# A change to a kernel

A Trainium2 kernel in Tile. Each change is traced through the code before it is run; then its result is given, and at the end why.

## The inputs

From the reference program:

~~~python
D_MODEL = 1024
BATCH = 1
SEQ = 1024
DEPTH = 2
N_MIXERS = 2
CONV_EXPAND = 2
CONV_WIDTH = D_MODEL * CONV_EXPAND
CONV_K = 3
HEAD_DIM = 64
HEADS_PER_GROUP = D_MODEL // HEAD_DIM
DILATED_GROUPS = ((128, 1), (512, 4), (2048, 16))
N_GROUPS = len(DILATED_GROUPS)
ATTN_WIDTH = HEADS_PER_GROUP * HEAD_DIM
QKV_COLS = N_GROUPS * 3 * ATTN_WIDTH
BLOCK = 128
N_BUCKETS = 32
MAX_DISTANCE = 2048
EPS = 1e-6
N_CONV_LAYERS = (DEPTH + 1) // 2
N_ATTN_LAYERS = DEPTH // 2
kernel_name = "hybrid_shortconv_dilated_attn_trunk"
_drawn_inputs = setup_inputs
def setup_inputs(seed: int = 0) -> dict:
    key = jax.random.key(seed)
    ks = jax.random.split(key, 12)
    f32 = jnp.float32
    nc, na = N_CONV_LAYERS, N_ATTN_LAYERS
    x = jax.random.normal(ks[0], (BATCH, SEQ, D_MODEL), f32)
    conv_norm = 1.0 + 0.1 * jax.random.normal(ks[1], (nc, D_MODEL), f32)
    conv_w_in = jax.random.normal(ks[2], (nc, D_MODEL, 4 * CONV_WIDTH), f32) * D_MODEL ** -0.5
    conv_w = jax.random.normal(ks[3], (nc, CONV_K, CONV_WIDTH), f32) * CONV_K ** -0.5
    conv_w_out = jax.random.normal(ks[4], (nc, CONV_WIDTH, D_MODEL), f32) * CONV_WIDTH ** -0.5
    attn_norm = 1.0 + 0.1 * jax.random.normal(ks[5], (na, D_MODEL), f32)
    attn_w_in = jax.random.normal(ks[6], (na, D_MODEL, QKV_COLS + ATTN_WIDTH), f32) * D_MODEL ** -0.5
    attn_q_gain = 1.0 + 0.1 * jax.random.normal(ks[7], (na, N_GROUPS, HEAD_DIM), f32)
    attn_k_gain = 1.0 + 0.1 * jax.random.normal(ks[8], (na, N_GROUPS, HEAD_DIM), f32)
    attn_w_out = jax.random.normal(ks[9], (na, ATTN_WIDTH, D_MODEL), f32) * ATTN_WIDTH ** -0.5
    rel_bias = 0.5 * jax.random.normal(ks[10], (N_BUCKETS, N_GROUPS * HEADS_PER_GROUP), f32)
    return {"x": x, "conv_norm": conv_norm, "conv_w_in": conv_w_in, "conv_w": conv_w,
            "conv_w_out": conv_w_out, "attn_norm": attn_norm, "attn_w_in": attn_w_in,
            "attn_q_gain": attn_q_gain, "attn_k_gain": attn_k_gain, "attn_w_out": attn_w_out,
            "rel_bias": rel_bias}
def setup_inputs(seed=0):
    import zlib
    import numpy as np
    out = dict(_drawn_inputs(seed))
    spreads = {}
    factors = {'attn_norm': 4.017, 'attn_q_gain': 8.0, 'attn_k_gain': 8.0}
    for name, (base, spread) in spreads.items():
        noise = np.random.default_rng([zlib.crc32(name.encode()), seed]).standard_normal(out[name].shape)
        drawn = base * np.exp(spread * noise) if base else spread * noise
        out[name] = __import__('jax').numpy.asarray(drawn.astype(out[name].dtype))
    for name, factor in factors.items():
        out[name] = (out[name] * factor).astype(out[name].dtype)
    return out
~~~

## The kernel

This version passes the check below. Parts that the changes do not touch are left out, as marked.

~~~python
import math
from contextlib import ExitStack
import numpy as np
import concourse.bass as bass
import concourse.tile as tile
from concourse import mybir
from concourse._compat import with_exitstack
F32 = mybir.dt.float32
F32R = mybir.dt.float32r
I32 = mybir.dt.int32
AF = mybir.ActivationFunctionType
OP = mybir.AluOpType
AX = mybir.AxisListType
PSUM = bass.MemoryType.PSUM
DRAM = bass.MemoryType.DRAM
P = 128
D = 1024
S = 1024
KT = D // P
HALF = 512
E = 2048
NE = E // P
H = 16
HP = H // 2
G = 3
EPS = 1e-6
NEG = -1.0e30
@with_exitstack
def trunk(ctx: ExitStack, tc: tile.TileContext, a, out):
    nc = tc.nc
    consts = ctx.enter_context(tc.tile_pool(name="consts", bufs=1))
    dram = ctx.enter_context(tc.tile_pool(name="dram", bufs=1, space=DRAM))
    bigp = ctx.enter_context(tc.tile_pool(name="bigp", bufs=1))
    wp = ctx.enter_context(tc.tile_pool(name="wp", bufs=4))
    pp = ctx.enter_context(tc.tile_pool(name="pp", bufs=3, space=PSUM))
    def const(name, shape):
        t = consts.tile(shape, F32, name=name)
        nc.gpsimd.dma_start(t, a[name])
        return t
    def load_w(src, n=1024, parts=1):
        w = {}
        list(load_parts(w, 0, src, parts, n))
        return w[0]
    def load_parts(w, k, src, parts, n=1024):
        lo = wp.tile([P, 1024], F32R, name="wlo", tag="wlo", bufs=3)[:, :n]
        hi = wp.tile([P, 1024], F32R, name="whi", tag="whi", bufs=3)[:, :n]
        raw = wp.tile([P, 1024], F32, name="wraw", tag="wraw", bufs=2)[:, :n]
        w[k] = hi, lo
        for c in range(parts):
            cs = slice(c * n // parts, (c + 1) * n // parts)
            nc.sync.dma_start(raw[:, cs], src[:, cs])
            nc.scalar.activation(hi[:, cs], raw[:, cs], AF.Copy)
            nc.vector.tensor_tensor(lo[:, cs], raw[:, cs], hi[:, cs].bitcast(F32), op=OP.subtract)
            yield
    def rsqrt(pool, src, n, name, y=None):
        if y is None:
            y = pool.tile([P, n], F32, name=name, tag=name)
        t = pool.tile([P, n], F32, name=name + "t", tag=name + "t")
        nc.vector.tensor_scalar(y.bitcast(I32), src.bitcast(I32), -0.5, 1597463007.0, op0=OP.mult, op1=OP.add)
        for _ in range(3):
            nc.vector.tensor_tensor(t, y, y, op=OP.mult)
            nc.vector.scalar_tensor_tensor(t, t, -0.5, src, op0=OP.mult, op1=OP.mult)
            nc.vector.scalar_tensor_tensor(y, t, 1.5, y, op0=OP.add, op1=OP.mult)
        return y
    g1 = consts.tile([P, KT], F32, name="conv_norm")
    nc.sync.dma_start(g1, a["conv_norm"])
    ident = const("ident", [P, P])
    ones = consts.tile([P, 1], F32, name="ones")
    nc.gpsimd.memset(ones, 1.0)
    ms2 = consts.tile([P, 8], F32, name="ms2")
    rtok = consts.tile([P, 24], F32, name="rtok")
    er2 = consts.tile([P, 32], F32, name="er2")
    sqacc = consts.tile([P, S], F32, name="sqacc")
    def mean_square(pool, acc, ps, n, view):
        for j in range(n):
            nc.tensor.matmul(ps[:, j:j + 1], view(acc, j), ones, start=True, stop=True)
    def stats(hf, pool, tmp):
        h4 = slice(4 * hf, 4 * hf + 4)
        ps = pool.tile([P, HALF], F32, name="pp", tag="pp")
        mean_square(tmp, sqacc, ps, 4, lambda t, j: t[:, hf * HALF + j * P:hf * HALF + (j + 1) * P])
        nc.vector.tensor_scalar(ms2[:, h4], ps[:, :4], 1.0 / D, EPS, op0=OP.mult, op1=OP.add)
        rsqrt(tmp, ms2[:, h4], 4, "rt", rtok[:, h4])
    def spread(hf, pool, tmp):
        cs = slice(hf * HALF, hf * HALF + HALF)
        for src in (rtok, ms2):
            pb = pool.tile([P, HALF], F32, name="pp", tag="pp")
            for j in range(4):
                b = hf * 4 + j
                nc.tensor.transpose(pb[:, j * P:(j + 1) * P], src[:, b:b + 1].to_broadcast([P, P]), ident)
            if src is rtok:
                nc.scalar.activation(R1[:, cs], pb, AF.Copy)
                nc.gpsimd.dma_start(rd[hf:hf + 1], R1[0:1, cs])
            else:
                mt = tmp.tile([P, HALF], F32, name="tmp", tag="tmp", bufs=4 if hf else 1)
                mc = mt.rearrange("p (c q) -> p c q", q=32)
                nc.vector.transpose(mc, pb.rearrange("p (c q) -> p c q", q=32))
                nc.vector.tensor_scalar(er2[:, hf * 16:(hf + 1) * 16], mc[:, :, 0], 8.0 * EPS, None, op0=OP.mult)
        if hf == 1:
            for n in range(2):
                nc.gpsimd.dma_start(rtok[:, 8:16].rearrange("p (c n) -> p n c", n=2)[:, n],
                                    rd[n].rearrange("(s c) -> s c", c=4))
            nc.gpsimd.dma_start(rtok[:, 16:24], rd.rearrange("n (s c) -> (n s) c", c=8))
    R1 = sqacc
    bigs = ExitStack()
    big = bigs.enter_context(tc.tile_pool(name="big", bufs=1))
    h = big.tile([P, KT, 2, S], F32R, name="h", tag="big")
    y0 = big.tile([P, 2, HALF], F32R, name="y0", tag="y0")
    y32 = bigp.tile([P, NE, S], F32, name="y32", tag="big")
    x1d = dram.tile([KT, P, S], F32, name="x1d")
    vecd = dram.tile([G, H, 512], F32, name="vecd")
    sk0 = dram.tile([H, P * 385], F32, name="sk0")
    sk1 = dram.tile([H, P * 385], F32, name="sk1")
    sk2 = dram.tile([H, P * 257], F32, name="sk2")
    szd = dram.tile([HP, P, S], F32, name="szd")
    yd = dram.tile([HP, P, S], F32, name="yd")
    od = dram.tile([HP, S, 2, 132], F32, name="od")
    rd = dram.tile([2, HALF], F32, name="rd")
    with tc.tile_pool(name="rp", bufs=1) as rp, tc.tile_pool(name="cps", bufs=4, space=PSUM) as cps, \
            tc.tile_pool(name="cst", bufs=1, space=PSUM) as cst:
        W = {}
        R = rp.tile([P, S], F32, name="R")
        R2 = rp.tile([P, S], F32, name="R2")
        def load_x(hf):
            cs = slice(hf * HALF, hf * HALF + HALF)
            for kt in range(KT):
                xt = y32[:, 8 + kt, cs]
                if hf == kt == 0:
# ... lines 128 to 130 left out
                hi, lo = h[:, kt, 0, cs], h[:, kt, 1, cs]
                nc.scalar.activation(hi, xt, AF.Copy, scale=g1[:, kt:kt + 1])
                nc.vector.scalar_tensor_tensor(lo, xt, g1[:, kt:kt + 1], hi.bitcast(F32), op0=OP.mult,
                                               op1=OP.subtract)
                if hf == kt == 0:
                    list(w0)
        def squares(hf, k0, k1):
            cs = slice(hf * HALF, hf * HALF + HALF)
            for kt in range(k0, k1):
                if kt == 0:
                    nc.scalar.activation(sqacc[:, cs], y32[:, 8, cs], AF.Square)
                    continue
                sq = y32[:, kt, cs]
                nc.scalar.activation(sq, y32[:, 8 + kt, cs], AF.Square)
                nc.gpsimd.tensor_tensor(sqacc[:, cs], sqacc[:, cs], sq, op=OP.add)
        rts = {}
        def row_stats(hf):
            cs = slice(hf * HALF, hf * HALF + HALF)
            ps = cst.tile([P, HALF], F32, name="st", tag="st")
            mean_square(cp, sqacc, ps, 4, lambda t, j: t[:, hf * HALF + j * P:hf * HALF + (j + 1) * P])
            ms = cp.tile([P, 4], F32, name="ms", tag="ms")
            nc.vector.tensor_scalar(ms, ps[:, :4], 1.0 / D, EPS, op0=OP.mult, op1=OP.add)
            rts[hf] = rsqrt(cp, ms, 4, "rt")
        def row_spread(hf):
            cs = slice(hf * HALF, hf * HALF + HALF)
            rt = rts[hf]
            pb = cst.tile([P, HALF], F32, name="st", tag="st")
            for j in range(4):
                nc.tensor.transpose(pb[:, j * P:(j + 1) * P], rt[:, j:j + 1].to_broadcast([P, P]), ident)
            nc.scalar.activation(R[:, cs], pb, AF.Copy)
            nc.scalar.activation(R2[:, cs], R[:, cs], AF.Square)
        cw = const("conv_w", [P, NE, 3])
        g2 = const("attn_norm", [P, KT])
        def tables(vp, v):
            if v == 0:
                nc.gpsimd.dma_start(rel[:32], a["rel_bias"])
                nc.gpsimd.memset(rel[32:33], NEG)
            oh = vp.tile([33, 512], F32, name="oh", tag="oh", bufs=1)
            nc.gpsimd.dma_start(oh, a["onehot"][v])
            pv = cst.tile([P, HALF], F32, name="st", tag="st")
            nc.tensor.matmul(pv[:H], rel[:, v * H:(v + 1) * H], oh, start=True, stop=True)
            vs = vp.tile([H, 512], F32, name="vs", tag="vs", bufs=1)
            nc.scalar.activation(vs, pv[:H], AF.Copy)
            nc.gpsimd.dma_start(vecd[v], vs)
        def skew(v, h0):
            sk, w = ((sk0, 384), (sk1, 384), (sk2, 256))[v]
            nc.gpsimd.dma_start(sk[h0:h0 + 4].rearrange("h (i m) -> i h m", m=w + 1)[:, :, :w],
                                vecd[v, h0:h0 + 4][None, :, :w].to_broadcast([P, 4, w]))
        with tc.tile_pool(name="cp", bufs=2) as cp:
            rel = cp.tile([33, G * H], F32, name="rel", tag="rel", bufs=1)
            for e in range(NE):
# ... lines 182 to 186 left out
                vb = cp.tile([P, 2 + S], F32, name="vb", tag="vb")
# ... lines 188 to 190 left out
                def unit(k, hf):
                    evac(k, hf, products(k, hf))
                def products(k, hf, pool=cps):
                    cs = slice(hf * HALF, hf * HALF + HALF)
                    if k not in W:
                        W[k] = load_w(a["conv_w_in"][e, k])
                    whi, wlo = W[k]
                    ps = pool.tile([P, HALF], F32, name="pp", tag="pp")
                    for kt in range(KT):
                        ws = slice(kt * P, kt * P + P)
                        nc.tensor.matmul(ps, whi[:, ws], h[:, kt, 0, cs], start=(kt == 0), stop=False)
                        nc.tensor.matmul(ps, whi[:, ws], h[:, kt, 1, cs], start=False, stop=False)
                        nc.tensor.matmul(ps, wlo[:, ws], h[:, kt, 0, cs], start=False, stop=(kt == KT - 1))
                    return ps
                def evac(k, hf, ps):
                    cs = slice(hf * HALF, hf * HALF + HALF)
                    if k == 0:
                        us[hf] = cp.tile([P, HALF], F32, name="us", tag="us")
# ... lines 209 to 211 left out
                    elif k == 2:
                        zs = cp.tile([P, HALF], F32, name="zs", tag="zs")
                        nc.vector.tensor_tensor(zs, ps, R[:, cs], op=OP.mult)
                        sz[hf] = cp.tile([P, HALF], F32, name="sz", tag="sz")
                        nc.scalar.activation(sz[hf], zs, AF.Silu)
                        nc.gpsimd.tensor_tensor(sz[hf], sz[hf], R[:, cs], op=OP.mult)
                    else:
                        t = cp.tile([P, HALF], F32, name="t", tag="t")
# ... lines 220 to 258 left out
    yhl = big.tile([P, NE, 2, HALF], F32R, name="yhl", tag="big")
    with tc.tile_pool(name="op", bufs=3) as op, \
            tc.tile_pool(name="x1p", bufs=10) as x1p:
        x1t = {}
        h1 = None
        def halves(hf, kt):
            return (y0[:, 0], y0[:, 1]) if hf == kt == 0 else (yhl[:, kt, 0], yhl[:, kt, 1])
        def split(hf):
            cs = slice(hf * HALF, hf * HALF + HALF)
            for kt in range(NE):
                hi, lo = halves(hf, kt)
                nc.scalar.activation(hi, y32[:, kt, cs], AF.Copy)
                nc.vector.tensor_tensor(lo, y32[:, kt, cs], hi.bitcast(F32), op=OP.subtract)
        def make_h1(hf, dt):
            cs = slice(hf * HALF, hf * HALF + HALF)
            hi, lo = h1[:, dt, 0, cs], h1[:, dt, 1, cs]
            nc.scalar.activation(hi, x1t[hf, dt], AF.Copy, scale=g2[:, dt:dt + 1])
            nc.vector.scalar_tensor_tensor(lo, x1t[hf, dt], g2[:, dt:dt + 1], hi.bitcast(F32), op0=OP.mult,
                                           op1=OP.subtract)
        for hf in range(2):
            cs = slice(hf * HALF, hf * HALF + HALF)
            split(hf)
            if hf == 1:
                h1 = bigp.tile([P, KT, 2, S], F32R, name="h1", tag="big")
                for dt in range(KT):
                    make_h1(0, dt)
            for dt in range(KT):
                xt = op.tile([P, HALF], F32, name="xr", tag="xr")
                nc.gpsimd.dma_start(xt, a["x"][hf, dt])
                ps = pp.tile([P, HALF], F32, name="pp", tag="pp")
# ... lines 289 to 297 left out
                x1 = x1p.tile([P, HALF], F32, name="x1", tag="x1")
# ... lines 299 to 303 left out
                else:
                    sq = op.tile([P, HALF], F32, name="sq", tag="sq", bufs=2)
# ... lines 306 to 316 left out
    with tc.tile_pool(name="opp", bufs=2, space=PSUM) as opp, tc.tile_pool(name="ptp", bufs=1, space=PSUM) as ptp, \
            tc.tile_pool(name="sp", bufs=2, space=PSUM) as sp, \
            tc.tile_pool(name="ap", bufs=2) as ap, tc.tile_pool(name="sm", bufs=2) as sm, \
            tc.manual_schedule(engines={mybir.EngineType.PE}):
        def temp(shape):
            t = ap.tile(shape, F32, name="tmp", tag="tmp", bufs=4)
            return t
        def raw_tile():
            t = ap.tile([P, HALF], F32, name="raw", tag="raw", bufs=4)
            return t
        def qk_tile(dt):
            t = ap.tile([P, S], dt, name="qk", tag="qk", bufs=10)
            return t
        def blk(t, g, b):
            if g == 0:
                return t[:, b * P:(b + 1) * P]
            if g == 1:
                return t.rearrange("p (n s c) -> p c n s", n=2, c=4)[:, b // 2, b % 2]
            return t.rearrange("p (i r) -> p r i", r=8)[:, b]
        items = []
        marks = {}
        y2 = {}
        def item(load=None):
            it = {"load": load, "thunks": [], "w": None}
            items.append(it)
            return it
        def project(it, load, hfs, done):
            it = item(load) if it is None else it
            def kt_step(hf, kt):
                cs = slice(hf * HALF, hf * HALF + HALF)
                whi, wlo = it["w"]
                if kt == 0:
                    it["ps"] = pp.tile([P, HALF], F32, name="pp", tag="pp")
                ps = it["ps"]
                ws = slice(kt * P, kt * P + P)
                nc.tensor.matmul(ps, whi[:, ws], h1[:, kt, 0, cs], start=(kt == 0), stop=False)
                nc.tensor.matmul(ps, whi[:, ws], h1[:, kt, 1, cs], start=False, stop=False)
                nc.tensor.matmul(ps, wlo[:, ws], h1[:, kt, 0, cs], start=False, stop=(kt == KT - 1))
                if kt == KT - 1:
                    done(hf, ps)
            for hf in hfs:
                for kt in range(KT):
                    it["thunks"].append((0.645, lambda hf=hf, kt=kt: kt_step(hf, kt)))
        def proj_z(hp):
            def done(hf, ps):
                cs = slice(hf * HALF, hf * HALF + HALF)
                zs = temp([P, HALF])
                nc.vector.tensor_tensor(zs, ps, R1[:, cs], op=OP.mult)
                nc.scalar.activation(zs, zs, AF.Silu)
                nc.gpsimd.dma_start(szd[hp, :, cs], zs)
            project(None, lambda: load_w(a["wz"][hp]), (0, 1), done)
        QK = {}
        def proj_qk(hp, g):
            u = {}
            def done(which):
                def f(hf, ps):
                    if "st" not in u:
                        u["st"] = sm.tile([P, 2, 32], F32, name="st", tag="st")
                    raw = raw_tile()
                    u[which, hf] = raw
                    nc.scalar.activation(raw, ps, AF.Copy, scale=gain[:, g, which:which + 1])
                    sq = temp([P, HALF])
                    nc.scalar.activation(sq, ps, AF.Square)
                    nc.vector.tensor_reduce(out=u["st"][:, which, hf * 16:(hf + 1) * 16],
                                            in_=sq.rearrange("p (c q) -> p c q", q=32), op=OP.add, axis=AX.X,
                                            apply_transpose=True)
                return f
            for which in range(2):
                project(None, lambda which=which: load_w(a["wqk"][hp, g, which]), (0, 1), done(which))
            def norm():
                pst = pp.tile([P, HALF], F32, name="pp", tag="pp")
                nc.tensor.matmul(pst[:, :64], swap, u["st"].rearrange("p w c -> p (w c)"), start=True, stop=True)
                ag = sm.tile([P, 2, 32], F32, name="ag", tag="ag")
                nc.vector.scalar_tensor_tensor(ag, pst[:, :64].rearrange("p (w c) -> p w c", w=2), 8.0 / 64,
                                               er2[:, None, :].to_broadcast([P, 2, 32]), op0=OP.mult, op1=OP.add)
                u["ri"] = rsqrt(sm, ag.rearrange("p w c -> p (w c)"), 64, "ri")
                QK[hp, g] = [qk_tile(F32) for _ in range(2)] if g == 2 else [qk_tile(F32R) for _ in range(5)]
            def scale(which, hf):
                lo, up = slice(0, 64), slice(64, 128)
                t = QK[hp, g]
                cs = slice(hf * HALF, hf * HALF + HALF)
                raw = u[which, hf]
                rb = temp([P, HALF])
                nc.vector.transpose(rb.rearrange("p (c q) -> p c q", q=32),
                                    u["ri"][:, which * 32 + hf * 16:which * 32 + (hf + 1) * 16, None]
                                    .to_broadcast([P, 16, 32]))
                if g == 2:
                    nc.gpsimd.tensor_tensor(t[which][:, cs], raw, rb, op=OP.mult)
                    return
                q0, q1, ql, k0, k1 = t
                q0f, q1f, k0f, k1f = (x.bitcast(F32) for x in (q0, q1, k0, k1))
                nc.vector.tensor_tensor(raw, raw, rb, op=OP.mult)
                if which == 0:
                    nc.scalar.activation(q0[lo, cs], raw[lo], AF.Copy)
                    nc.scalar.activation(q0[up, cs], raw[lo], AF.Copy)
                    nc.scalar.activation(q1[lo, cs], raw[up], AF.Copy)
                    nc.scalar.activation(q1[up, cs], raw[up], AF.Copy)
                    nc.gpsimd.tensor_tensor(ql[lo, cs], raw[lo], q0f[lo, cs], op=OP.subtract)
                    nc.gpsimd.tensor_tensor(ql[up, cs], raw[up], q1f[up, cs], op=OP.subtract)
                else:
                    nc.scalar.activation(k0[lo, cs], raw[lo], AF.Copy)
                    nc.scalar.activation(k1[up, cs], raw[up], AF.Copy)
                    nc.vector.tensor_tensor(k0[up, cs], raw[lo], k0f[lo, cs], op=OP.subtract)
                    nc.vector.tensor_tensor(k1[lo, cs], raw[up], k1f[up, cs], op=OP.subtract)
            return [norm] + [lambda w=w, hf=hf: scale(w, hf) for hf in range(2) for w in range(2)]
        VS = {}
        def proj_v(quad, g):
            it = item(lambda: (load_w(a["wv"][quad, g, 0]), load_w(a["wv"][quad, g, 1])))
            wide = {}
            def step(b, kt):
                if (quad, g) not in VS:
                    VS[quad, g] = ap.tile([P, 8, 256], F32, name="V", tag="V")
                V = VS[quad, g]
                if b % 2 == 0 and kt == 0:
                    wide["ps"] = pp.tile([P, 2, 256], F32, name="pp", tag="pp")
                ps = wide["ps"][:, b % 2]
                whi, wlo = it["w"][kt // 4]
                ws = slice((kt % 4) * 256, (kt % 4) * 256 + 256)
                hs, hl = blk(h1[:, kt, 0], g, b), blk(h1[:, kt, 1], g, b)
                nc.tensor.matmul(ps, hs, whi[:, ws], start=(kt == 0), stop=False)
                nc.tensor.matmul(ps, hs, wlo[:, ws], start=False, stop=False)
                nc.tensor.matmul(ps, hl, whi[:, ws], start=False, stop=(kt == KT - 1))
                if kt == KT - 1 and b % 2:
                    for j in (b - 1, b):
                        nc.scalar.activation(V[:, j], wide["ps"][:, j % 2], AF.Copy,
                                             scale=rtok[:, 8 * g + j:8 * g + j + 1])
            for b in range(8):
                for kt in range(KT):
                    it["thunks"].append((0.325, lambda b=b, kt=kt: step(b, kt)))
        flip = [0]
        def copy(dst, src):
            flip[0] += 1
            if flip[0] % 2:
                nc.vector.tensor_copy(dst, src)
            else:
                nc.scalar.activation(dst, src, AF.Copy)
        def attention(hp, g):
            u = {}
            quad = hp // 2
            lo, up = slice(0, 64), slice(64, 128)
            def prefetch():
                bt = []
                n = 128 if g == 2 else 256
                sk, w = ((sk0, 384), (sk1, 384), (sk2, 256))[g]
                for s in range(2):
                    b0 = ap.tile([P, 256], F32, name="bt", tag="bt", bufs=4)
                    nc.gpsimd.dma_start(b0[:, :n], sk[2 * hp + s, 127:127 + P * w]
                                        .rearrange("(i m) -> i m", m=w)[:, :n])
                    bt.append(b0)
                u["bt"] = bt
            def begin():
                if g == 2:
                    u["or"] = ap.tile([P, 8, 2, 132], F32, name="or", tag="or", bufs=1)
                    nc.gpsimd.dma_start(u["or"], od[hp].rearrange("(i r) g e -> i r g e", r=8))
                    u["sz"] = ap.tile([P, S], F32, name="sz", tag="sz")
                    nc.gpsimd.dma_start(u["sz"], szd[hp])
                u["nl"] = sm.tile([P, 8, 4], F32, name="nl", tag="nl", bufs=3)
            def nml(j, s):
                return u["nl"][:, j, s:s + 1], u["nl"][:, j, 2 + s:3 + s]
            def make(s, js, po_new, po_last, first):
                st = {}
                hs = lo if s == 0 else up
                def A():
                    if first:
                        begin()
                    t = QK[hp, g]
                    ps = sp.tile([P, 4, P], F32, name="ps", tag="ps")
                    xs = ap.tile([P, 4, P], F32, name="xs", tag="xs")
                    st["xs"] = xs
                    st["c"] = []
                    todo = []
                    for n, j in enumerate(js):
                        if g == 2:
                            nc.tensor.matmul(ps[:, n], blk(t[0], 2, j)[hs], blk(t[1], 2, j)[hs], start=True, stop=True)
                            x0, nk, vb = n, 1, [j]
                            bias = u["bt"][s][:, 0:128]
                        else:
                            alone = j == 0 if g == 0 else j % 2 == 0
                            x0, nk = 2 * n, 1 if alone else 2
                            vb = [j] if alone else [j - 1, j]
                            bias = u["bt"][s][:, 128:256] if alone else u["bt"][s]
                            ql, q, k = t[2], t[s], t[3 + s]
                            if g == 0:
                                kv = k[:, 0:256] if alone else k[:, (j - 1) * P:(j + 1) * P]
                            else:
                                kv = k.rearrange("p (m c) -> p c m", c=4)[:, j // 2]
                            out_ = ps[:, x0:x0 + 2]
                            nc.tensor.matmul(out_, blk(q, g, j), kv, start=True, stop=False)
                            nc.tensor.matmul(out_, blk(ql, g, j)[hs], kv[hs], start=False, stop=True)
                        st["c"] += [(x0 + i, j, vb[i], i == 0, i == nk - 1) for i in range(nk)]
                        todo.append((x0, nk, j, bias))
                    for x0, nk, j, bias in todo:
                        nm, L = nml(j, s)
                        x = xs[:, x0:x0 + nk].rearrange("p a b -> p (a b)")
                        nc.vector.tensor_tensor_reduce(out=x, in0=ps[:, x0:x0 + nk].rearrange("p a b -> p (a b)"),
                                                       in1=bias, op0=OP.add, op1=OP.min, scale=-1.0, scalar=3e38,
                                                       accum_out=nm)
                        nc.scalar.activation(x, x, AF.Exp, bias=nm, scale=-1.0, accum_out=L)
                def B():
                    pt = ptp.tile([P, 4, P], F32, name="pt", tag="pt")
                    n = len(st["c"])
                    for i, c in enumerate(st["c"]):
                        nc.tensor.transpose(pt[:, i], st["xs"][:, c[0]], ident)
                    pts = ap.tile([P, 4, P], F32, name="pts", tag="pts")
                    copy(pts[:, :n], pt[:, :n])
                    st["pts"] = pts
                def C():
                    if po_new:
                        u["po"] = opp.tile([P, 4, P], F32, name="po", tag="po")
                    po = u["po"]
                    V = VS[quad, g]
                    c0 = (hp % 2) * 128 + 64 * s
                    for i, (x, j, vb, f, l) in enumerate(st["c"]):
                        nc.tensor.matmul(po[:, j % 4, 64 * s:64 * s + 64], st["pts"][:, i], V[:, vb, c0:c0 + 64],
                                         start=f, stop=l)
                    if po_last:
                        finish(js[-1] // 4)
                return [A, B, C]
            def finish(q):
                if g < 2:
                    ow = ap.tile([P, 4, 132], F32, name="ow", tag="ow", bufs=1)
                    copy(ow[:, :, 0:128], u["po"])
                    nc.gpsimd.tensor_copy(ow[:, :, 128:132], u["nl"][:, 4 * q:4 * q + 4])
                    if g == 0:
                        nc.gpsimd.dma_start(od[hp, :, 0].rearrange("(b t) e -> t b e", b=8)[:, 4 * q:4 * q + 4], ow)
                    else:
                        for c in range(2):
                            nc.gpsimd.dma_start(od[hp, :, 1].rearrange("(n s c) e -> s c n e", n=2, c=4)[:, 2 * q + c],
                                                ow[:, 2 * c:2 * c + 2])
                    return
                r4 = slice(4 * q, 4 * q + 4)
                po, or_, nm, L = u["po"], u["or"], u["nl"][:, :, 0:2], u["nl"][:, :, 2:4]
                f = sm.tile([P, 4, 3, 2], F32, name="f", tag="f")
                den = sm.tile([P, 4, 3, 2], F32, name="den", tag="den")
                mx = sm.tile([P, 4, 1, 2], F32, name="mx", tag="mx")
# ... lines 552 to 556 left out
                nc.scalar.activation(f, f, AF.Exp)
                nc.vector.tensor_tensor(den[:, :, 0:2], f[:, :, 0:2], or_[:, r4, :, 130:132], op=OP.mult)
                nc.vector.tensor_tensor(den[:, :, 2], f[:, :, 2], L[:, r4], op=OP.mult)
                nc.vector.tensor_tensor(den[:, :, 0], den[:, :, 0], den[:, :, 1], op=OP.add)
                nc.vector.tensor_tensor(mx[:, :, 0], den[:, :, 0], den[:, :, 2], op=OP.add)
                nc.vector.reciprocal(mx, mx)
                nc.vector.tensor_tensor(f, f, mx.to_broadcast([P, 4, 3, 2]), op=OP.mult)
                oa, ob, oc = temp([P, 4, 2, 64]), temp([P, 4, 2, 64]), temp([P, 4, 2, 64])
                def weigh(eng, o, i, w):
                    eng.tensor_tensor(o, i, f[:, :, w, :, None].to_broadcast([P, 4, 2, 64]), op=OP.mult)
# ... lines 567 to 572 left out
            def D(q):
                pt = ptp.tile([P, 4, P], F32, name="pt", tag="pt")
                for rr in range(4):
                    nc.tensor.transpose(pt[:, rr], u["oa", q][:, rr].rearrange("p s e -> p (s e)"), ident)
                yv = u["sz"].rearrange("p (i r) -> p r i", r=8)[:, 4 * q:4 * q + 4]
                nc.vector.tensor_tensor(yv, pt, yv, op=OP.mult)
                if q == 1:
                    if hp < 6:
                        nc.gpsimd.dma_start(yd[hp], u["sz"])
                    else:
                        split_y(hp, u["sz"])
            steps = []
            for q in range(2):
                for s in range(2):
                    for js in ([[4 * q, 4 * q + 1, 4 * q + 2, 4 * q + 3]] if g == 2 else
                               [[4 * q, 4 * q + 1], [4 * q + 2, 4 * q + 3]]):
                        first = not steps
                        po_new = s == 0 and js[0] == 4 * q
                        po_last = s == 1 and js[-1] == 4 * q + 3
                        steps.append(make(s, js, po_new, po_last, first))
                        if g == 2 and po_last:
                            steps[-1] += [lambda: None, lambda q=q: D(q)]
            return steps, prefetch
        units = []
        for quad in range(4):
            for g in range(G):
                for hp in (2 * quad, 2 * quad + 1):
                    units.append((hp, g))
        def place(th, fs, gap):
            for i, f in enumerate(fs):
                th.insert((5, 7, 10, 13, 16)[i] * gap + i, (0.15 if i == 0 else 0.0, f))
        pending = None
        for n, (hp, g) in enumerate(units):
            norm = proj_qk(hp, g)
            if pending is not None:
                place(items[pending[0]]["thunks"], pending[1], 1 if pending[2] else 2)
            pending = (len(items), norm, hp % 2 == 1)
            if hp % 2 == 0:
                proj_v(hp // 2, g)
            if n == 0:
                items[1]["thunks"].insert(4, (1.0, lambda: stats(1, pp, sm)))
                items[2]["thunks"].insert(4, (1.0, lambda: spread(1, pp, ap)))
                for i in range(HP):
                    proj_z(i)
            marks[hp, g] = len(items)
        def load_y(kt):
            t = qk_tile(F32)
            nc.sync.dma_start(t, yd[kt])
            return t
        def split_y(kt, src, hfs=(0, 1)):
            if kt in y2:
                pass
            elif kt < 2:
                y2[kt] = [qk_tile(F32R), qk_tile(F32R)]
            else:
                if "t" not in y2:
                    y2["t"] = bigp.tile([P, KT, 2, S], F32R, name="y2", tag="big")
                y2[kt] = [y2["t"][:, kt, 0], y2["t"][:, kt, 1]]
            hi, lo = y2[kt]
            for hf in hfs:
                cs = slice(hf * HALF, hf * HALF + HALF)
                nc.scalar.activation(hi[:, cs], src[:, cs], AF.Copy)
                nc.vector.tensor_tensor(lo[:, cs], src[:, cs], hi[:, cs].bitcast(F32), op=OP.subtract)
        def early():
            y2["raw"] = [load_y(0), load_y(1)]
            split_y(0, y2["raw"][0])
            split_y(1, y2["raw"][1])
            y2["raw"] += [load_y(2), load_y(3)]
        def late(hf):
            if hf == 0:
                y2["raw"] += [load_y(4), load_y(5)]
            for kt in range(2, 6):
                split_y(kt, y2["raw"][kt], (hf,))
        part = {}
        def out1(dt):
            it = item(lambda: load_w(a["wo1"][dt], 768))
            def step(hf, kt):
                cs = slice(hf * HALF, hf * HALF + HALF)
                if hf == 0 and kt == 0:
                    if dt < 6:
                        part[dt] = qk_tile(F32)
                    else:
                        if dt == 6:
                            part["t"] = ap.tile([P, 2, S], F32, name="V", tag="V")
                        part[dt] = part["t"][:, dt - 6]
                    nc.gpsimd.dma_start(part[dt], x1d[dt])
                whi, wlo = it["w"]
                if kt == 0:
                    it["ps", hf] = pp.tile([P, HALF], F32, name="pp", tag="pp")
                ps = it["ps", hf]
                ws = slice(kt * P, kt * P + P)
                hi, lo = y2[kt]
                nc.tensor.matmul(ps, whi[:, ws], hi[:, cs], start=(kt == 0), stop=False)
                nc.tensor.matmul(ps, whi[:, ws], lo[:, cs], start=False, stop=False)
                nc.tensor.matmul(ps, wlo[:, ws], hi[:, cs], start=False, stop=(kt == 5))
                if kt == 5:
                    nc.vector.tensor_tensor(part[dt][:, cs], ps, part[dt][:, cs], op=OP.add)
            for hf in range(2):
                for kt in range(6):
                    it["thunks"].append((0.645, lambda hf=hf, kt=kt: step(hf, kt)))
        tail = len(items)
        for dt in range(KT):
            out1(dt)
        items[tail - 1]["thunks"].insert(8, (0.0, early))
        wait = (1.5, lambda: None)
        norm = [(0.0, fn) for fn in pending[1]]
        first = items[tail]["thunks"]
        first[:] = ([(0.0, lambda: late(0))] + first[0:2] + first[6:8] + [norm[0], wait, norm[1], norm[2]] + first[2:4] +
                    [norm[3], norm[4]] + first[4:6] + [(0.0, lambda: late(1)), wait] + first[8:])
        flat = []
        ends = {}
        for n, it in enumerate(items):
            if n == 0:
                flat.append((0, lambda it=it: it.update(w=it["load"]())))
            if n + 1 < len(items) and items[n + 1]["load"]:
                flat.append((0, lambda nx=items[n + 1]: nx.update(w=nx["load"]())))
            flat += it["thunks"]
            for k, v in marks.items():
                if v == n:
                    ends[k] = sum(c for c, _ in flat)
        pos = [0, 0.0]
        def fill(to):
            while pos[0] < len(flat) and pos[1] < to:
                c, f = flat[pos[0]]
                f()
                pos[0] += 1
                pos[1] += c
        LEAD = 14.0
        LAST = 15.0
        steps = []
        begins = {}
        AHEAD = 2
        ORDER = ((0, 0.0), (1, 0.6), (2, 0.8), (4, 0.9))
        for n, un in enumerate(units):
            st, begin = attention(*un)
            begins[max(0, len(steps) - AHEAD)] = begin
            t0 = ends[un] + LEAD
            t1 = ends[units[n + 1]] + LEAD if n + 1 < len(units) else t0 + LAST
            for i, x in enumerate(st):
                steps.append((t0 + (t1 - t0) * i / len(st), (t1 - t0) / len(st), x))
        t0, dt = steps[-1][:2]
        steps += [(t0 + dt * (i + 1), dt, []) for i in range(4)]
        for k in range(len(steps)):
            if k in begins:
                begins[k]()
# ... lines 718 to 724 left out
        for dt in range(KT):
            ws = slice(dt * P, dt * P + P)
            for hf in range(2):
                cs = slice(hf * HALF, hf * HALF + HALF)
                ps = pp.tile([P, HALF], F32, name="pp", tag="pp")
# ... lines 730 to 736 left out
def t5_bucket(dist):
    d = np.maximum(dist, 1).astype(np.float32)
    large = 16 + (np.log(d / np.float32(16)) / np.float32(math.log(2048 / 16)) * np.float32(16)).astype(np.int32)
    return np.where(dist < 16, dist, np.minimum(large, 31))
def onehots():
    oh = np.zeros((G, 33, 512), np.float32)
    m = np.arange(512)
    n = 127 - m
    for v, (step, dil, ok) in enumerate([
            (255 - m, 1, m < 383),
            (255 - m, 4, m < 383),
            (n // 2, 16, (m < 255) & (n % 2 == 0))]):
        ok = ok & (step >= 0) & (step <= 128)
        row = np.where(ok, t5_bucket(np.clip(step, 0, 128) * dil), 32)
        oh[v, row, m] = 1.0
    return oh
def blocks(w, kt, n):
    k, c = w.shape
    return np.ascontiguousarray(w.reshape(k // (kt * P), kt, P, c // n, n).transpose(3, 0, 2, 1, 4)
                                .reshape(c // n, k // (kt * P), P, kt * n))
def kernel(x, conv_norm, conv_w_in, conv_w, conv_w_out, attn_norm, attn_w_in, attn_q_gain, attn_k_gain, attn_w_out,
           rel_bias):
# ... lines 759 to 761 left out
    xT = np.asarray(x)[0].T
    wi = np.asarray(conv_w_in)[0].reshape(D, 4, NE, P)
    aw = np.asarray(attn_w_in)[0]
    qkv = aw[:, :G * 3 * D].reshape(D, G, 3, D)
    sw = np.zeros((P, P), np.float32)
    for p in range(P):
        sw[p, (p // 64) * 64 + p % 32] = 1.0
        sw[p, (p // 64) * 64 + 32 + p % 32] = 1.0
    arrays = {
        "x": f(xT.reshape(KT, P, 2, HALF).transpose(2, 0, 1, 3)),
        "conv_norm": f(np.asarray(conv_norm)[0].reshape(KT, P).T),
        "attn_norm": f(np.asarray(attn_norm)[0].reshape(KT, P).T),
        "conv_w_in": f(wi[:, [2, 1, 3, 0]].reshape(KT, P, 4, NE, P).transpose(3, 2, 1, 0, 4).reshape(NE, 4, P, D)),
        "conv_w": f(np.asarray(conv_w)[0].reshape(3, NE, P).transpose(2, 1, 0)),
        "conv_w_out": blocks(np.asarray(conv_w_out)[0], 8, P),
        "wqk": f(qkv[:, :, 0:2].reshape(KT, P, G, 2, HP, P).transpose(4, 2, 3, 1, 0, 5).reshape(HP, G, 2, P, D)),
        "wv": f(qkv[:, :, 2].reshape(2, 4, P, G, 4, 256).transpose(4, 3, 0, 2, 1, 5).reshape(4, G, 2, P, D)),
        "wz": blocks(aw[:, G * 3 * D:], 8, P)[:, 0],
        "wo1": blocks(np.asarray(attn_w_out)[0, :768], 6, P)[:, 0],
        "wo2": f(np.asarray(attn_w_out)[0, 768:].reshape(2, P, D)),
        "gain": f(np.tile(np.stack([np.asarray(attn_q_gain)[0], np.asarray(attn_k_gain)[0]], 1), (1, 1, 2))
                  .transpose(2, 0, 1)),
        "rel_bias": f(np.asarray(rel_bias)),
        "onehot": onehots(),
        "ident": np.eye(P, dtype=np.float32),
        "swap": sw,
    }
    nc = bacc.Bacc("TRN2", target_bir_lowering=False, num_devices=1)
    args = {n: nc.dram_tensor(f"in_{n}", v.shape, mybir.dt.from_np(v.dtype), kind="ExternalInput").ap()
            for n, v in arrays.items()}
    o = nc.dram_tensor("out_x", (KT, P, S), F32, kind="ExternalOutput").ap()
    with tile.TileContext(nc, schedule_with_timeline_sim=True) as tc:
        trunk(tc, args, o)
    r = run_bass_kernel_spmd(nc, [{f"in_{n}": v for n, v in arrays.items()}], core_ids=[0])
    return f(r.results[0]["out_x"].reshape(D, S).T).reshape(1, S, D)
~~~

## The check

Each version is built for the chip and then run in the instruction-level simulator with its race detector on. The run must end, and the outputs must be finite and agree with the reference within bounds. A version can fail by a data race, a semaphore race, a deadlock, NaN or inf, wrong values, a read of memory that it has not written, or a refusal by the build. The simulator fills memory that was never written with NaN and refuses most reads of bytes that still belong to an earlier tile. Tile gives a tile its slot at its first write; tiles of one tag take their slots in the order in which the code first writes them, while other ready work may be reordered; a deadlock over slots is found when the kernel is built.

## Change 1, to the kernel above

~~~diff
--- before.py
+++ after.py
@@ -68,7 +68,7 @@
     ones = consts.tile([P, 1], F32, name="ones")
     nc.gpsimd.memset(ones, 1.0)
     ms2 = consts.tile([P, 8], F32, name="ms2")
-    rtok = consts.tile([P, 24], F32, name="rtok")
+    rtok = consts.tile([P, 8], F32, name="rtok")
     er2 = consts.tile([P, 32], F32, name="er2")
     sqacc = consts.tile([P, S], F32, name="sqacc")
     def mean_square(pool, acc, ps, n, view):
@@ -89,17 +89,11 @@
                 nc.tensor.transpose(pb[:, j * P:(j + 1) * P], src[:, b:b + 1].to_broadcast([P, P]), ident)
             if src is rtok:
                 nc.scalar.activation(R1[:, cs], pb, AF.Copy)
-                nc.gpsimd.dma_start(rd[hf:hf + 1], R1[0:1, cs])
             else:
                 mt = tmp.tile([P, HALF], F32, name="tmp", tag="tmp", bufs=4 if hf else 1)
                 mc = mt.rearrange("p (c q) -> p c q", q=32)
                 nc.vector.transpose(mc, pb.rearrange("p (c q) -> p c q", q=32))
                 nc.vector.tensor_scalar(er2[:, hf * 16:(hf + 1) * 16], mc[:, :, 0], 8.0 * EPS, None, op0=OP.mult)
-        if hf == 1:
-            for n in range(2):
-                nc.gpsimd.dma_start(rtok[:, 8:16].rearrange("p (c n) -> p n c", n=2)[:, n],
-                                    rd[n].rearrange("(s c) -> s c", c=4))
-            nc.gpsimd.dma_start(rtok[:, 16:24], rd.rearrange("n (s c) -> (n s) c", c=8))
     R1 = sqacc
     bigs = ExitStack()
     big = bigs.enter_context(tc.tile_pool(name="big", bufs=1))
@@ -114,7 +108,6 @@
     szd = dram.tile([HP, P, S], F32, name="szd")
     yd = dram.tile([HP, P, S], F32, name="yd")
     od = dram.tile([HP, S, 2, 132], F32, name="od")
-    rd = dram.tile([2, HALF], F32, name="rd")
     with tc.tile_pool(name="rp", bufs=1) as rp, tc.tile_pool(name="cps", bufs=4, space=PSUM) as cps, \
             tc.tile_pool(name="cst", bufs=1, space=PSUM) as cst:
         W = {}
@@ -420,29 +413,22 @@
                     nc.vector.tensor_tensor(k1[lo, cs], raw[up], k1f[up, cs], op=OP.subtract)
             return [norm] + [lambda w=w, hf=hf: scale(w, hf) for hf in range(2) for w in range(2)]
         VS = {}
-        def proj_v(quad, g):
-            it = item(lambda: (load_w(a["wv"][quad, g, 0]), load_w(a["wv"][quad, g, 1])))
-            wide = {}
-            def step(b, kt):
-                if (quad, g) not in VS:
-                    VS[quad, g] = ap.tile([P, 8, 256], F32, name="V", tag="V")
-                V = VS[quad, g]
-                if b % 2 == 0 and kt == 0:
-                    wide["ps"] = pp.tile([P, 2, 256], F32, name="pp", tag="pp")
-                ps = wide["ps"][:, b % 2]
-                whi, wlo = it["w"][kt // 4]
-                ws = slice((kt % 4) * 256, (kt % 4) * 256 + 256)
-                hs, hl = blk(h1[:, kt, 0], g, b), blk(h1[:, kt, 1], g, b)
-                nc.tensor.matmul(ps, hs, whi[:, ws], start=(kt == 0), stop=False)
-                nc.tensor.matmul(ps, hs, wlo[:, ws], start=False, stop=False)
-                nc.tensor.matmul(ps, hl, whi[:, ws], start=False, stop=(kt == KT - 1))
-                if kt == KT - 1 and b % 2:
-                    for j in (b - 1, b):
-                        nc.scalar.activation(V[:, j], wide["ps"][:, j % 2], AF.Copy,
-                                             scale=rtok[:, 8 * g + j:8 * g + j + 1])
-            for b in range(8):
-                for kt in range(KT):
-                    it["thunks"].append((0.325, lambda b=b, kt=kt: step(b, kt)))
+        def proj_v(hp, g):
+            vt = []
+            def done(hf, ps):
+                if hf == 0:
+                    vt.append(ap.tile([P, S], F32, name="vt", tag="vt", bufs=2))
+                cs = slice(hf * HALF, hf * HALF + HALF)
+                nc.vector.tensor_tensor(vt[0][:, cs], ps, R1[:, cs], op=OP.mult)
+            project(None, lambda: load_w(a["wv"][hp, g]), (0, 1), done)
+            def turn(q):
+                if q == 0:
+                    VS[hp, g] = ap.tile([P, 8, P], F32, name="V", tag="V", bufs=2)
+                pv = pp.tile([P, 4, P], F32, name="pp", tag="pp")
+                for i in range(4):
+                    nc.tensor.transpose(pv[:, i], blk(vt[0], g, 4 * q + i), ident)
+                copy(VS[hp, g][:, 4 * q:4 * q + 4], pv)
+            return [lambda q=q: turn(q) for q in range(2)]
         flip = [0]
         def copy(dst, src):
             flip[0] += 1
@@ -452,7 +438,6 @@
                 nc.scalar.activation(dst, src, AF.Copy)
         def attention(hp, g):
             u = {}
-            quad = hp // 2
             lo, up = slice(0, 64), slice(64, 128)
             def prefetch():
                 bt = []
@@ -524,8 +509,8 @@
                     if po_new:
                         u["po"] = opp.tile([P, 4, P], F32, name="po", tag="po")
                     po = u["po"]
-                    V = VS[quad, g]
-                    c0 = (hp % 2) * 128 + 64 * s
+                    V = VS[hp, g]
+                    c0 = 64 * s
                     for i, (x, j, vb, f, l) in enumerate(st["c"]):
                         nc.tensor.matmul(po[:, j % 4, 64 * s:64 * s + 64], st["pts"][:, i], V[:, vb, c0:c0 + 64],
                                          start=f, stop=l)
@@ -598,23 +583,19 @@
             for g in range(G):
                 for hp in (2 * quad, 2 * quad + 1):
                     units.append((hp, g))
-        def place(th, fs, gap):
-            for i, f in enumerate(fs):
-                th.insert((5, 7, 10, 13, 16)[i] * gap + i, (0.15 if i == 0 else 0.0, f))
-        pending = None
+        turns = []
         for n, (hp, g) in enumerate(units):
             norm = proj_qk(hp, g)
-            if pending is not None:
-                place(items[pending[0]]["thunks"], pending[1], 1 if pending[2] else 2)
-            pending = (len(items), norm, hp % 2 == 1)
-            if hp % 2 == 0:
-                proj_v(hp // 2, g)
+            turns.append((len(items) + 1, proj_v(hp, g)))
+            th = items[-1]["thunks"]
+            for i, f in enumerate(norm):
+                th.insert((5, 7, 10, 13, 16)[i] + i, (0.15 if i == 0 else 0.0, f))
             if n == 0:
                 items[1]["thunks"].insert(4, (1.0, lambda: stats(1, pp, sm)))
                 items[2]["thunks"].insert(4, (1.0, lambda: spread(1, pp, ap)))
                 for i in range(HP):
                     proj_z(i)
-            marks[hp, g] = len(items)
+            marks[hp, g] = turns[-1][0]
         def load_y(kt):
             t = qk_tile(F32)
             nc.sync.dma_start(t, yd[kt])
@@ -652,9 +633,7 @@
                     if dt < 6:
                         part[dt] = qk_tile(F32)
                     else:
-                        if dt == 6:
-                            part["t"] = ap.tile([P, 2, S], F32, name="V", tag="V")
-                        part[dt] = part["t"][:, dt - 6]
+                        part[dt] = ap.tile([P, S], F32, name="V", tag="V", bufs=2)
                     nc.gpsimd.dma_start(part[dt], x1d[dt])
                 whi, wlo = it["w"]
                 if kt == 0:
@@ -675,10 +654,13 @@
             out1(dt)
         items[tail - 1]["thunks"].insert(8, (0.0, early))
         wait = (1.5, lambda: None)
-        norm = [(0.0, fn) for fn in pending[1]]
+        for at, (t0, t1) in turns[:-1]:
+            items[at]["thunks"].insert(4, (0.5, t0))
+            items[at]["thunks"].insert(10, (0.5, t1))
+        t0, t1 = ((0.5, fn) for fn in turns[-1][1])
         first = items[tail]["thunks"]
-        first[:] = ([(0.0, lambda: late(0))] + first[0:2] + first[6:8] + [norm[0], wait, norm[1], norm[2]] + first[2:4] +
-                    [norm[3], norm[4]] + first[4:6] + [(0.0, lambda: late(1)), wait] + first[8:])
+        first[:] = ([(0.0, lambda: late(0))] + first[0:2] + first[6:8] + [t0] + first[2:4] + [t1] +
+                    first[4:6] + [(0.0, lambda: late(1)), wait] + first[8:])
         flat = []
         ends = {}
         for n, it in enumerate(items):
@@ -775,7 +757,7 @@
         "conv_w": f(np.asarray(conv_w)[0].reshape(3, NE, P).transpose(2, 1, 0)),
         "conv_w_out": blocks(np.asarray(conv_w_out)[0], 8, P),
         "wqk": f(qkv[:, :, 0:2].reshape(KT, P, G, 2, HP, P).transpose(4, 2, 3, 1, 0, 5).reshape(HP, G, 2, P, D)),
-        "wv": f(qkv[:, :, 2].reshape(2, 4, P, G, 4, 256).transpose(4, 3, 0, 2, 1, 5).reshape(4, G, 2, P, D)),
+        "wv": f(qkv[:, :, 2].reshape(KT, P, G, HP, P).transpose(3, 2, 1, 0, 4).reshape(HP, G, P, D)),
         "wz": blocks(aw[:, G * 3 * D:], 8, P)[:, 0],
         "wo1": blocks(np.asarray(attn_w_out)[0, :768], 6, P)[:, 0],
         "wo2": f(np.asarray(attn_w_out)[0, 768:].reshape(2, P, D)),
~~~

### Trace

1. Hunks in the diff's order.
- `rtok` shrinks from [P, 24] to [P, 8] in `consts`.
- `spread` loses the `rd` store and the three gathers into `rtok[:, 8:24]`. DRAM tile `rd` goes.
- `proj_v(hp, g)` becomes an ordinary `project` plus `done` into a new tag "vt" ([P, S], bufs=2). `turn(q)` transposes through a `pp` tile into tag "V", now [P, 8, P], bufs=2.
- `attention` and `C` read `VS[hp, g]` at `c0 = 64 * s`.
- The unit loop drops `place`, puts the norm thunks in the V item, and keeps `turns`. `marks` becomes `turns[-1][0]`.
- `part[6]` and `part[7]` each take a "V" tile.
- The turns are inserted into later items, and `first` of the tail gets t0 and t1.
- The host layout of `wv` changes.

2. `rtok` and `rd`. Is there a reader of columns 8 to 23 left? The printed reader was the old `proj_v`, which is removed with its writers. `stats` writes `rtok[:, h4]` with h4 at 0:4 or 4:8, and `spread` reads b = 0..7. All fit in 8 columns.

3. `wv` layout. The reshape (KT, P, G, HP, P) with transpose (3, 2, 1, 0, 4) gives (HP, G, P, KT, P), then (HP, G, P, 1024). `load_w(a["wv"][hp, g])` takes [P, 1024], and `whi[:, ws]` is the 128 V columns of k-tile kt. Head s of the pair has columns 64s to 64s+63, which agrees with `c0`. Old columns were quad*256 + (hp%2)*128, which equals hp*128.

4. V values. `ps` is [V column, token], and `R1` holds the token's scale on every partition, so `vt` is scaled V transposed. `blk(vt[0], g, b)` selects the same 128 tokens as `blk(h1[:, kt, 0], g, b)` did, so the transpose has token rows and V columns. Input, identity and output are F32 and the four outputs fill one 2 KiB bank. Values agree.

5. R1 in the first unit. Is the second half written before `done(1)`? Item 2 is the first V item. `spread(1)` is inserted at 4 and `done(1)` runs at its last projection thunk. `norm`, inserted at 5, is pushed to 6, after `er2` is written. Closed for hf=1; the call for hf=0 is in lines left out, and the old `proj_z` already needed it.

6. Space. Old "V" was 2 x 8 KiB. New "V" is 2 x 4 KiB and "vt" 2 x 4 KiB, the same sum. No growth.

7. Indices. `turns.append((len(items) + 1, proj_v(hp, g)))` takes the length first, so unit 0 gets 3, an existing `proj_z` item later. Later units get the next unit's first item, and the last gets `tail`. The norm insertions land at 5, 8, 12, 16, 20 in a list that is 20 long at the last one. In range.

8. "qk" slots (10; five per unit for g < 2). Costs per middle unit: 48 x 0.645 + 0.15 + 1.0 = 32.11. Norm of unit n+2 comes at about ends[n+1] + 13.5. The last A of a g < 2 unit n is at ends[n+1] + 14 - 4 = +10, so it is traced earlier. Closed.

9. "V" slots, middle units. V(n+2) needs the slot of V(n), released by the last C of unit n. Steps have B, C and D at lags 1, 2 and 4 by `ORDER`, fractions 0.6, 0.8 and 0.9 (the loop body using them is left out). So the last C of unit n is placed at ends[n+1] + 14 + 1.8 dt, dt being that of unit n+1. With n+1 at g=2, dt is about 8 and this is +28.4. `turn(0)` of unit n+2 is at +23.4. So its copy is traced before the C that frees its slot. Does this stall PE, whose order is manual? In that qk item hf0's `ps` is one `pp` slot, pv0 the second, hf1's `ps` the third. pv1 at index 10 can take hf0's slot, because hf0 ended at index 8 and its `done` reads `ps` only in ScalarE work, which may be scheduled past the waiting copy. PE then reaches C. This place closes if that ready work is reordered.

10. The tail, unit 23 (hp 7, g=2). `first` is now
`[late(0)] + first[0:2] + first[6:8] + [t0] + first[2:4] + [t1] + first[4:6] + [late(1), wait] + first[8:]`.
`first[0:2]` opens hf0's `pp` tile at kt=0, and `first[6:8]` opens hf1's. Neither can be released before its kt=5, which comes after t1. With `bufs=3` on `pp`, one slot remains. t0 takes it for pv0. t1 then executes `pv = pp.tile([P, 4, P], ...)`, a fourth tile, so pv0 must have been released first.

11. Is four allocations with one open already seen? In the passing item 2, a V tile is open while `spread(1)` takes two and norm one, so a freed slot can be reused out of rotation. The question in the tail is therefore only whether pv0 can be freed before t1's transposes.

12. pv0 is freed by `copy(VS[hp, g][:, 4 * q:4 * q + 4], pv)`. For q=0 this is the first write of V(23), and it needs a "V" slot of two. V(22) is in use by the unit 22 attention, and V(21) until the last C of unit 21. When is that C?
- ends[22] is the end of the first qk item of unit 23.
- From there: second qk item 10.32, V item 10.32 + 0.15 = 10.47, out1(0) 7.74 + 1.0 + 1.5 = 10.24. So ends[23] = ends[22] + 31.03, and unit 22, with four steps, has dt = 7.76.
- Last C of unit 21: 14 + 7.76 + 0.8 x 7.76 = +27.97.
- t0: 10.32 + 10.47 + 4 x 0.645 = +23.37.
- t1: 23.37 + 0.5 + 2 x 0.645 = +25.16.
So `fill` issues t1 before that C.

13. PE order is fixed by `tc.manual_schedule(engines={mybir.EngineType.PE})`. PE meets t1's transposes, waiting for a `pp` slot. Two slots are held by hf0 and hf1, whose remaining matmuls follow t1 on PE. The third is held by pv0, whose copy waits for V(21), whose last reader is a C matmul also behind t1 on PE. Reordering VectorE or ScalarE helps none of the three. The cycle closes: t1 -> pv0's copy -> V(21) -> C of unit 21 -> t1.

14. Does the unseen loop matter? `ORDER` has four pairs and four padding steps follow, which fits the largest lag of 4. Escape would need that C before +25.16, and even the 0.6 point of the step is at 21.76 + 4.66 = +26.42. The old tail put only `norm[0]` there, one `pp` tile whose reader needed no "V" slot.

15. The remaining change: `part[6]` and `part[7]` take "V" slots after V(22) and V(23), later than the cycle. No value, layout or space fault was found. The slot cycle at the tail follows on every schedule that keeps PE's order, and the build is where it would be found. The forecast is a deadlock.

Verdict before the run: it deadlocks (chance of passing: 8 in 100).

### Result

The version deadlocked.

~~~text
DeadlockException: Deadlock detected!
Tile wraw_16425 (needed by I-16426, InstDMACopy from kernel.py::51) is waiting for a slot of tag 'wraw' (without tag= or offset=, a tile's tag is its name) of pool 'wp' (bufs=2); all of that tag's slots are held by wraw_16198, wraw_16298.
Tile whi_16197 (needed by I-16200, InstActivation from kernel.py::52) is waiting for a slot of tag 'whi' (without tag= or offset=, a tile's tag is its name) of pool 'wp' (bufs=3); all of that tag's slots are held by whi_15848, whi_15994, whi_16123.
Tile V_16042 (needed by I-16048, InstActivation from kernel.py::438) is waiting for a slot of tag 'V' (without tag= or offset=, a tile's tag is its name) of pool 'ap' (bufs=2); all of that tag's slots are held by V_15210, V_15614.
Tile pp_16055 (needed by I-16056, InstMatmult from kernel.py::429) is waiting for a slot of tag 'pp' (without tag= or offset=, a tile's tag is its name) of pool 'pp' (bufs=3); all of that tag's slots are held by pp_16014, pp_16035, pp_16043.
Tile qk_16202 (needed by I-16203, InstDMACopy from kernel.py::637) is waiting for a slot of tag 'qk' (without tag= or offset=, a tile's tag is its name) of pool 'ap' (bufs=10); all of that tag's slots are held by qk_15490, qk_15491, qk_15894, qk_15895, qk_15925, qk_15926, qk_15931, qk_15932, qk_16012, qk_16128.
If the tiles on a line above must be live at the same time, raise bufs= for their tag or give some of them another tag.
  line 775, in kernel: with tile.TileContext(nc, schedule_with_timeline_sim=True) as tc:
~~~

## Trying a fix

Steps 12 and 13 found it: `V_16042` waits on `V_15210` and `V_15614`, while `pp_16055` waits on `pp_16014`, `pp_16035` and `pp_16043`. Both turns must follow unit 21's last `C`; moving them behind the item's matmuls also closes both `out1` accumulators first, without another buffer.

~~~diff
--- before.py
+++ after.py
@@ -660,6 +660,6 @@
         t0, t1 = ((0.5, fn) for fn in turns[-1][1])
         first = items[tail]["thunks"]
-        first[:] = ([(0.0, lambda: late(0))] + first[0:2] + first[6:8] + [t0] + first[2:4] + [t1] +
-                    first[4:6] + [(0.0, lambda: late(1)), wait] + first[8:])
+        first[:] = ([(0.0, lambda: late(0))] + first[0:2] + first[6:8] + first[2:6] +
+                    [(0.0, lambda: late(1)), wait] + first[8:] + [t0, t1])
         flat = []
         ends = {}
~~~

`t0` moves from +23.37 to 20.79 + 5.16 + 1.5 + 2.58 = +30.03, after the last `C` of unit 21 at +27.97. Both `out1` tiles are then complete, and `ends[23]` keeps its sum. Unit 23 starts only at about +45, so `VS` exists before its `C`. No space is added. The remaining risks are the left-out step loop and a fault hidden behind the deadlock, such as one in the "qk" tail or the values; both look smaller than the fault closed. Chance of passing: 85 in 100.

The patched version passed the check.

The run confirms that the build finds no slot cycle and that the simulator's check passes; the patched version was not run on a chip. The patch cures the fault. It gives up the placing of both turns among the tail item's matmuls, and moving `t1` alone was not tested. That both turns "must follow" unit 21's last `C` says more than steps 12 and 13 show: the request that holds up PE is `t1`'s, and the copy of `t0` may wait for its "V" slot as long as PE can still reach that `C`. That `t0` follows unit 21's last `C` rests on the left-out step loop. The middle turns of step 9 keep the same reliance on slots and reordering.

## Why change 1 failed

The rule is that a PSUM tile stays held until its evacuation has run, and that evacuation cannot start until its destination has a slot. If that slot's last reader stands on PE behind a request for a PSUM tile of the same tag, the tag's other slots cannot be freed before that request either, and PE's order is fixed, PE cannot advance. Before the change, of the thunks put among the matmuls of `out1(0)` only `norm[0]` took a `pp` tile, and its reader needed no "V" slot.

On a chip. The build stops while the instructions are being ordered, so no program exists and nothing reaches a chip.

The trace in hindsight. The forecast was right, and steps 10 to 13 decided it. The sums of steps 8 and 9 hold: 32.11, +10, +28.4 and +23.4. Step 14's "only `norm[0]`" is right for `pp` tiles; other norm thunks stood there too, and they take none. Step 12's arithmetic recounts: 31.03, 7.76, +27.97, +23.37, +25.16. Steps 9, 12 and 14 rest on the left-out loop body that uses `ORDER`, and on lag fractions read as such. The patched version passed with both turns moved behind the tail item's matmuls, which agrees with steps 12 and 13. It left the middle turns as they were, so step 9's doubt about them is answered for this build.

To carry over. When a PSUM tile is freed by a copy into a tile of a small tag, and the engine's order is manual, check that the slot's last reader comes before the first request for that PSUM tag that needs this tile's slot. Where interleaved accumulators already hold the other slots, that is the next request.
